# A change to a kernel

A Trainium2 kernel in raw Bass. Each change is traced through the code before it is run; then its result is given, and at the end why.

## The inputs

From the reference program:

~~~python
D_MODEL = 1024
BATCH = 1
SEQ = 256
DEPTH = 2
N_MIXERS = 2
N_A = (DEPTH + N_MIXERS - 1) // N_MIXERS
N_B = DEPTH // N_MIXERS
RWKV_HEAD = 64
RWKV_HEADS = D_MODEL // RWKV_HEAD
D_DECAY_LORA = max(32, int(round(1.8 * D_MODEL ** 0.5 / 32)) * 32)
D_AAA_LORA = max(32, int(round(1.8 * D_MODEL ** 0.5 / 32)) * 32)
D_MV_LORA = max(32, int(round(1.3 * D_MODEL ** 0.5 / 32)) * 32)
D_GATE_LORA = max(32, int(round(0.6 * D_MODEL ** 0.8 / 32)) * 32)
GN_EPS = RWKV_HEAD * 1e-5
ATT_HEADS = 16
ATT_HEAD_DIM = D_MODEL // ATT_HEADS
KV_LATENT = 128
IDX_HEADS = 8
IDX_DIM = 64
TOPK_MAX = 256
TOPK_DIV = 4
Q_BLOCK = 128
DSA_PROJ = ATT_HEADS * ATT_HEAD_DIM + KV_LATENT + IDX_HEADS * IDX_DIM + IDX_DIM + IDX_HEADS
REL_BUCKETS = 32
REL_MAX_DIST = 128
FFN_HIDDEN = -(-8 * D_MODEL // (3 * 256)) * 256
DEEPNORM_ALPHA = (2 * DEPTH) ** 0.25
DEEPNORM_BETA = (8 * DEPTH) ** -0.25
LN_EPS = 1e-5
DEPTH_2 = 4
N_MIXERS_2 = 3
N_FOX_LAYERS = (DEPTH_2 + 2) // 3
def setup_inputs(seed=0):
    out = dict(first_inputs(seed))
    for name, value in second_inputs(seed + 1).items():
        if name != "x":
            out[name + "_2"] = value
    return out
def setup_inputs(seed=0):
    import zlib
    import numpy as np
    out = dict(_drawn_inputs(seed))
    spreads = {}
    factors = {'rwkv_w1': 5.678,
     'rwkv_w2': 6.048,
     'rwkv_a1': 2.706,
     'rwkv_a2': 2.688,
     'rwkv_k_k': 5.525,
     'rwkv_k_a': 3.451,
     'rwkv_lnx_g': 4.338,
     'rwkv_lnx_b': 4.184,
     'dsa_kv_norm': 6.44,
     'fox_q_gain_2': 8.0,
     'fox_k_gain_2': 8.0,
     'gla_o_gain_2': 4.555,
     'gdn_o_gain_2': 5.702}
    for name, (base, spread) in spreads.items():
        noise = np.random.default_rng([zlib.crc32(name.encode()), seed]).standard_normal(out[name].shape)
        drawn = base * np.exp(spread * noise) if base else spread * noise
        out[name] = jnp.asarray(drawn.astype(out[name].dtype))
    for name, factor in factors.items():
        out[name] = (out[name] * factor).astype(out[name].dtype)
    return out
~~~

## The kernel

This version passes the check below. Parts that the changes do not touch are left out, as marked.

~~~python
from contextlib import ExitStack, contextmanager
import numpy as np
import concourse.bass as bass
from concourse import mybir
F32 = mybir.dt.float32
F32R = mybir.dt.float32r
U32 = mybir.dt.uint32
ALU = mybir.AluOpType
ACT = mybir.ActivationFunctionType
AX_X = mybir.AxisListType.X
P = 128
T = 256
NT = T // P
D = 1024
KD = D // P
# ... lines 16 to 53 left out
    where, at = {}, 0
# ... lines 55 to 58 left out
class Core:
    def __init__(self, nc, a, ctx):
# ... lines 61 to 66 left out
        self.at = base
# ... lines 68 to 80 left out
        self.s1 = self.hth_at
        self.s2 = top
        self.ps = ctx.enter_context(nc.psum_tensor("ps", [P, 8, COLS], F32))
# ... lines 84 to 100 left out
    def place(self, name, shape, offset, dt=F32):
        n = int(np.prod(shape[1:])) * 4
        assert offset + n <= 229344, (name, offset, n)
        self.names += 1
        return self.nc.alloc_sbuf_tensor_at(f"{name}_{self.names}", shape, dt, offset=offset)
# ... lines 106 to 113 left out
        at, w = self.where[name]
# ... lines 115 to 133 left out
    def issue(self, sp, upto):
        upto = min(upto, len(self.chunks))
        while self.issued < upto:
# ... lines 137 to 143 left out
            for c0, n in c["cols"]:
                src = c["w"][c["k0"] * P:(c["k0"] + c["nk"]) * P, c0:c0 + n].rearrange("(k p) n -> p k n", p=P)
# ... lines 146 to 174 left out
    def mm_block(self, pe, blk, hi, lo, xh, xl, out, ready=None, stop=True, between=None):
        for i, c in enumerate(blk):
# ... lines 177 to 186 left out
    def mm_tiles(self, pe, blk, hi, lo, xh, xl, out, tail, tile0=None, ready=None, between=None):
        head, tail = blk[:len(blk) - tail], blk[len(blk) - tail:]
        self.mm_block(pe, head, hi, lo, xh, xl, out, ready, stop=False)
        for t in range(NT):
            for i, c in enumerate(tail):
# ... lines 192 to 208 left out
        def sem(what):
            if what not in sems:
                sems[what] = nc.alloc_semaphore(f"{name}_{what}", num=self.numbers.pop(0))
            return sems[what]
# ... lines 213 to 221 left out
        self.eng, self.sem, self.n = eng, sem, 0
# ... lines 223 to 234 left out
    def __init__(self, core, at, items, sums, turn, turn_at=0):
        self.core, self.items = core, items
# ... lines 237 to 240 left out
        core = self.core
# ... lines 242 to 252 left out
        core = self.core
# ... lines 254 to 259 left out
        core = self.core
# ... lines 261 to 266 left out
        core, nb = self.core, COLS // P
# ... lines 268 to 282 left out
def stage_begin(core, items, h):
    nc, a, ps = core.nc, core.a, core.ps
# ... lines 285 to 290 left out
    with core.stage("begin") as (block, sem):
# ... lines 292 to 309 left out
        def _(pe):
# ... lines 311 to 316 left out
            for i, n in enumerate((80, P, 96)):
# ... lines 318 to 332 left out
        def _(act):
# ... lines 334 to 337 left out
            for i, n in enumerate((80, P, 96)):
# ... lines 339 to 362 left out
class Splits:
    def __init__(self, core, names, ahead=None):
        self.core = core
# ... lines 366 to 370 left out
        core.rings = self.hi, self.lo
# ... lines 372 to 374 left out
        self.at = {c["g"]: n for n, c in enumerate(self.chunks)}
        self.done = {"act": taken, "dve": taken}
    def first(self, blk):
# ... lines 378 to 392 left out
        self.core, self.split, self.src = core, split, src
        self.hi, self.lo = core.act_pair()
    def pe(self, pe, sem):
        nc, ps = self.core.nc, self.core.ps
# ... lines 397 to 422 left out
    def __init__(self, core, tag, split, name, src, base=0, gate=None, tmp=None):
        self.core, self.tag, self.split, self.src, self.base, self.gate, self.tmp = core, tag, split, src, base, gate, tmp
# ... lines 425 to 430 left out
    def pe(self, pe, sem, between=None):
        core, s, y = self.core, self.split, self.src
# ... lines 433 to 458 left out
        core, nc = self.core, self.core.nc
# ... lines 460 to 473 left out
class Norm:
    def __init__(self, core, tag, out, name, at):
        self.core, self.tag, self.out, self.job, self.split = core, tag, out, core.jobs[name], out.split
        self.hi, self.lo = core.act_pair()
        self.first = out.split.first(self.job[0])
# ... lines 479 to 491 left out
        core, nc, ps = self.core, self.core.nc, self.core.ps
# ... lines 493 to 498 left out
        core, s = self.core, self.split
# ... lines 500 to 540 left out
class Rms(Norm):
# ... lines 542 to 545 left out
    def pe(self, pe, sem):
        x = self.xdone(sem)
        def first(t, i, j):
# ... lines 549 to 556 left out
        self.out.pe(pe, sem, first)
# ... lines 558 to 562 left out
    def act(self, act, sem):
# ... lines 564 to 566 left out
        self.split.act(act, self.first + 2)
# ... lines 568 to 570 left out
    def dve(self, dve, sem):
# ... lines 572 to 576 left out
        self.split.dve(dve, self.first + 2)
# ... lines 578 to 582 left out
class LnRms(Norm):
    def __init__(self, core, tag, out, name, ln, scale, at, after):
        super().__init__(core, tag, out, name, at + 8192)
        self.ln, self.scale, self.after = ln, scale, after
# ... lines 587 to 603 left out
    def act(self, act, sem):
        self.out.act(act, sem)
        self.split.act(act, self.first + 2)
# ... lines 607 to 611 left out
    def dve(self, dve, sem):
        nc, x = self.core.nc, self.core.x
        def normed(t):
# ... lines 615 to 617 left out
            nc.vector.scalar_tensor_tensor(x[:, t, :], x[:, t, :], self.mv[:, t, 0:1], self.gb[:, 0, :], ALU.subtract, ALU.mult).then_inc(self.s(sem, "xg"), 1)
            dve.wait_ge(self.s(sem, "xg"), t + 1)
# ... lines 620 to 629 left out
        self.split.dve(dve, self.first + 2)
# ... lines 631 to 638 left out
class Ln(Norm):
    def __init__(self, core, tag, out, name, ln, mod, at, after=None):
        super().__init__(core, tag, out, name, at + 16384)
        self.ln, self.mod, self.after = ln, mod, after
# ... lines 643 to 675 left out
    def act(self, act, sem):
# ... lines 677 to 681 left out
        self.split.act(act, self.first + 2)
# ... lines 683 to 689 left out
    def dve(self, dve, sem):
        nc, core = self.core.nc, self.core
        l, i = self.ln
        ml, sh, sc = self.mod
        at = KD * (2 * l + i)
# ... lines 695 to 704 left out
        self.split.dve(dve, self.first + 2)
# ... lines 706 to 708 left out
    def pool(self, pool, sem):
        nc, core = self.core.nc, self.core
# ... lines 711 to 719 left out
        for t in range(NT):
            nc.gpsimd.tensor_tensor(core.x[:, t, :], self.xn[:, t, :], self.gb[:, 0, :], ALU.mult).then_inc(self.s(sem, "xg"), 1)
            pool.wait_ge(self.s(sem, "xg"), t + 1)
            nc.gpsimd.tensor_tensor(core.x[:, t, :], core.x[:, t, :], self.gb[:, 1, :], ALU.add).then_inc(self.s(sem, "xgb"), 1)
class Rest:
    def __init__(self, core, norm, dst, side, scaled, silu=None):
        self.core, self.norm, self.dst, self.side, self.scaled, self.silu = core, norm, dst, side, scaled, silu
# ... lines 727 to 733 left out
        core, s, x = self.core, self.split, self.norm
# ... lines 735 to 741 left out
    def act(self, act, sem):
# ... lines 743 to 745 left out
        at = 0
        for n, blk in enumerate(self.job):
# ... lines 748 to 761 left out
    def dve(self, dve, sem):
        self.norm.dve(dve, sem)
        for n, blk in enumerate(self.job):
# ... lines 765 to 769 left out
class Gated:
    def __init__(self, core, norm, gh, gl, at):
        self.core, self.norm, self.hi, self.lo = core, norm, gh, gl
# ... lines 773 to 787 left out
        core, s, x = self.core, self.split, self.norm
# ... lines 789 to 799 left out
    def act(self, act, sem):
        nc, at = self.core.nc, self.split.first(self.job[0])
# ... lines 802 to 816 left out
    def dve(self, dve, sem):
        nc, at = self.core.nc, self.split.first(self.job[0])
# ... lines 819 to 840 left out
        self.core, self.src, self.banks = core, src, banks
        self.hi, self.lo = core.act_pair()
    def turn(self, pe, sem, t):
        core, nc, ps = self.core, self.core.nc, self.core.ps
# ... lines 845 to 867 left out
        core, s, c, y = self.core, self.split, self.list[m], self.src
# ... lines 869 to 878 left out
    def pe(self, pe, sem, between=None):
# ... lines 880 to 898 left out
def stage_seam(core, before, name, scale, at, dst, side, silu=None, ahead=None):
# ... lines 900 to 934 left out
def stage_ffn(core, l, before, name, dst, side, scale=None, at=None, silu=None, ahead=None, bias=None):
    prev, y = before
    lead = core.s0 + 2 * 22528
    gy = lead + 24832 if at is None else at + 16384 + 256
    gh = core.place("ffn_gh", [P, F // P, T], core.s0, F32R)
    gl = core.place("ffn_gl", [P, F // P, T], core.s0 + 22528, F32R)
    tmp = core.place("gy", [P, D // COLS, NT, COLS], gy)
    split = Splits(core, (prev, f"ffn_in{l}", f"ffn_out{l}", name), ahead)
    out = Out(core, "y", split, prev, Turned(core, split, y), 0, (l, GT1), tmp)
    ln = Ln(core, "m", out, f"ffn_in{l}", (l, 0), (l, SH2, SC2), lead)
    back = Out(core, "z", split, f"ffn_out{l}", Gated(core, ln, gh, gl, gy), 1, (l, GT2), tmp)
    if scale is None:
        norm = Ln(core, "n", back, name, (l, 1), (l + 1, SH1, SC1), lead, ln)
    else:
        norm = LnRms(core, "n", back, name, (l, 1), scale, at, ln)
    body = Rest(core, norm, dst, side, scale is not None, silu)
    with core.stage(f"{prev}_{name}") as (block, sem):
        @block.sync
        def _(sp):
            core.issue(sp, out.job[-1][-1]["g"] + 1)
            sp.wait_ge(sem("y_turn"), KD // 2)
            ln.sync(sp, sem)
            core.issue(sp, back.job[0][0]["g"] + 1)
            norm.sync(sp, sem)
            core.issue(sp, body.job[0][0]["g"] + 1 + NRAW)
            sp.wait_ge(core.used, back.job[-1][-1]["idx"] + 1)
            if bias is not None:
                BiasTable(core).fetch(sp, sem, bias)
            body.run("sync", 0, sp, sem)
            core.issue(sp, body.job[-1][-1]["g"] + 1 + NRAW)
            if bias is not None:
                sp.wait_ge(sem("bias"), 16)
        @block.tensor
        def _(pe):
            body.pe(pe, sem)
        @block.scalar
        def _(act):
            body.act(act, sem)
        @block.vector
        def _(dve):
            body.dve(dve, sem)
        @block.gpsimd
        def _(pool):
            ln.pool(pool, sem)
            body.pool(pool, sem)
def stage_last(core, before):
    prev, mixer = before
    split = Splits(core, (prev,))
    out = OutTiles(core, split, prev, mixer.y)
    core.at_end = True
    with core.stage("last") as (block, sem):
        @block.sync
        def _(sp):
            dst = core.a["out"].rearrange("a (i p) d -> p (a i) d", p=P)
            core.issue(sp, out.job[-1][-1]["g"] + 1)
            for n, t in ((0, 0), (0, 1), (1, 0), (1, 1)):
                cols = slice(n * COLS, n * COLS + COLS)
                sp.wait_ge(out.s(sem, "x"), NT * n + t + 1)
                sp.dma_start(dst[:, t, cols], core.x[:, t, cols]).then_inc(core.stored, 16)
            sp.wait_ge(core.stored, 64)
        @block.tensor
        def _(pe):
            mixer.pe(pe, sem, out)
            out.pe(pe, sem)
        @block.scalar
        def _(act):
            mixer.act(act, sem, split)
            out.act(act, sem)
        @block.vector
        def _(dve):
            mixer.dve(dve, sem, split)
            out.dve(dve, sem)
            out.tile(dve, sem, 0)
            out.tile(dve, sem, 1)
H64 = 16
GN_EPS = 64 * 1e-5
class RwkvMemory:
    def __init__(self, core):
        o = core.s0
        self.r, self.k, self.v, self.lw, self.a, self.g = (
            core.place(n, [P, NT, D], o + 8192 * i) for i, n in enumerate(("r", "k", "v", "lw", "a", "g")))
        self.free = o + 6 * 8192
def mix(core, dve, sem, m, dx, h, xs):
# ... lines 1018 to 1024 stand in the diff
    chunks = [c for blk in job for c in blk]
    per = len(chunks) // 3
    used = lambda n: chunks[n]["idx"] + 1
    hi, lo = core.split_rings()
    xh, xl = core.act_pair()
    part = [slice(q * KG, q * KG + KG) for q in range(2)]
    with core.stage("rwkv_in") as (block, sem):
        def steps(split, taken, operand, mixed):
            for n in range(len(chunks) + NSPL):
                if n % per == 0 and n < len(chunks):
                    mixed(n // per)
                    if n == 0:
                        operand(0, 0)
                        operand(0, 1)
                if n > per and n < len(chunks) and n % per in (1, 2):
                    operand(n // per, n % per - 1)
                if n >= NSPL + 1 and (n - NSPL) % 2 == 1:
                    taken((n - NSPL) // 2)
                if n < len(chunks):
                    split(chunks[n])
        @block.sync
        def _(sp):
            core.issue(sp, NRAW)
            sp.dma_start(w1[:, :, :], a["rwkv_w1"][0].rearrange("(k p) n -> p k n", p=P)).then_inc(sem("low_w"), 16)
            sp.dma_start(a1[:, :, :], a["rwkv_a1"][0].rearrange("(k p) n -> p k n", p=P)).then_inc(sem("low_w"), 16)
            sp.dma_start(g1[:, :, :], a["rwkv_g1"][0].rearrange("(k p) n -> p k n", p=P)).then_inc(sem("low_w"), 16)
            core.issue(sp, chunks[len(chunks) // 2]["g"])
            sp.dma_start(core.con[:, 2 * P:], a["consts"][:, 2 * P:]).then_inc(core.consts, 16)
            core.issue(sp, chunks[-1]["g"] + 1 + NRAW)
            sp.wait_ge(sem("low_w"), 48)
            sp.wait_ge(core.consts, 16)
        @block.tensor
        def _(pe):
            core.keep_warm(12, 3, core.x[:, 0, 0:COLS])
            for n, blk in enumerate(job):
                if n >= 2:
                    pe.wait_ge(sem("taken"), NT * (n - 1))
                ready = (lambda t, k: pe.wait_ge(sem("xlo"), n // 2 * 2 + k // KG)) if n % 2 == 0 else None
                core.mm_block(pe, blk, hi, lo, xh, xl, lambda t: ps[:, 2 * (n % 2) + t, :], ready)
        @block.scalar
        def _(act):
            def operand(i, q):
                act.wait_ge(sem("xs"), KD * i + KG * q + KG)
                if i:
                    act.wait_ge(core.used, used(per * i - 2 + q))
                nc.scalar.copy(xh[:, part[q], :], xs[:, part[q], :]).then_inc(sem("xhi"), 1)
            def taken(n):
                act.wait_ge(core.used, used(2 * n + 1))
                for t in range(NT):
                    dst = (m.r, m.k, m.v)[n // 2][:, t, n % 2 * COLS:n % 2 * COLS + COLS]
                    nc.scalar.copy(dst, ps[:, 2 * (n % 2) + t, :]).then_inc(sem("taken"), 1)
            steps(lambda c: core.split_hi(act, hi, c), taken, operand, lambda i: None)
        @block.vector
        def _(dve):
            nc.vector.tensor_scalar(dx[:, :, 0:1], h[:, :, 0:1], -1.0, None, ALU.mult).then_inc(sem("diff"), 1)
            nc.vector.tensor_tensor(dx[:, :, 1:T], h[:, :, 0:T - 1], h[:, :, 1:T], ALU.subtract).then_inc(sem("diff"), 1)
            dve.wait_ge(sem("diff"), 2)
            def mixed(i):
                if i:
                    dve.wait_ge(sem("xhi"), 2 * i)
                    dve.wait_ge(sem("xlo"), 2 * i)
                mix(core, dve, sem, i if i < 3 else 4, dx, h, xs)
            def operand(i, q):
                dve.wait_ge(sem("xhi"), 2 * i + q + 1)
                if i:
                    dve.wait_ge(core.used, used(per * i - 2 + q))
# ... lines 1091 to 1111 stand in the diff
        def _(sp):
            def load(dst, src):
                sp.dma_start(dst, src).then_inc(sem("weights"), 16)
            for i, n in enumerate(("rwkv_k_k", "rwkv_k_a")):
                sp.dma_start(rows[:, i, :], a[n].broadcast_to([P, D])).then_inc(sem("rows"), 16)
            sp.dma_start(rows[:, 2, :], a["rwkv_r_k"].rearrange("a h j -> a (h j)").broadcast_to([P, D])).then_inc(sem("rows"), 16)
            load(w2[0:64, :], a["rwkv_w2"][0])
            load(w2[64:65, :], a["rwkv_w0"])
            load(a2[0:64, :], a["rwkv_a2"][0])
            load(a2[64:65, :], a["rwkv_a0"])
            load(g2[:, 0, :], a["rwkv_g2"][0, 0:P])
            load(g2[0:32, 1, :], a["rwkv_g2"][0, P:160])
            core.issue_mod(sp, items)
# ... lines 1125 to 1133 stand in the diff
            nc.vector.reduce_sum(st[:, 0:32], by_head(scr), axis=AX_X).then_inc(sem("n2"), 1)
            dve.wait_ge(sem("n2"), 2)
            nc.vector.tensor_scalar(st[:, 32:64], st[:, 0:32], 1e-24, None, ALU.max).then_inc(sem("n2"), 1)
            dve.wait_ge(sem("rn"), 1)
            nc.vector.tensor_tensor(by_head(kk), by_head(kk), bc_in(st[:, 32:64], 64), ALU.mult).then_inc(sem("kk_done"), 1)
            dve.wait_ge(sem("up_out"), 4)
            link = Link(dve, sem("dve"))
            link(nc.vector.scalar_tensor_tensor(scr[:, :, :], m.a[:, :, :], -1.0, bc_out(rows[:, 1, :], NT), ALU.add, ALU.mult))
            link(nc.vector.scalar_tensor_tensor(flat(m.k), flat(scr), 1.0, flat(m.k), ALU.add, ALU.mult))
# ... lines 1143 to 1157 stand in the diff
            for i in range(3):
                pe.wait_ge(sem("low"), (1, 2, 4)[i])
                for t in range(NT):
                    tok = slice(t * P, t * P + P)
                    for c in range(2):
                        u = i * 4 + t * 2 + c
                        if u >= 4:
                            pe.wait_ge(sem("up_out"), u - 3)
                        out = ps[:, 4 + u % 4, :]
                        cols = slice(c * COLS, c * COLS + COLS)
                        if i < 2:
                            r = nc.tensor.matmul(out, low[0:65, i, 0, tok], (a2, w2)[i][0:65, cols], start=True, stop=True)
                        else:
                            nc.tensor.matmul(out, low[:, 2, 0, tok], g2[:, 0, cols], start=True, stop=False)
                            r = nc.tensor.matmul(out, low[0:32, 2, 1, tok], g2[0:32, 1, cols], start=False, stop=True)
                        r.then_inc(sem("up"), 1)
                if i == 1:
                    ada.pe_turn(pe, sem, 0)
                    ada.pe_sums(pe, sem, 1)
            ada.pe_turn(pe, sem, 1)
        @block.scalar
# ... lines 1179 to 1187 stand in the diff
            for u in range(12):
                i, t, c = u // 4, u // 2 % 2, u % 2
                act.wait_ge(sem("up"), u + 1)
                dst = (m.a, m.lw, m.g)[i][:, t, c * COLS:c * COLS + COLS]
                nc.scalar.activation(dst, ps[:, 4 + u % 4, :], ACT.Copy if i == 2 else ACT.Sigmoid).then_inc(sem("up_out"), 1)
                if u == 7:
                    ada.act_part(act, sem, 1)
        @block.gpsimd
        def _(pool):
            pool.wait_ge(sem("rows"), 48)
            nc.gpsimd.tensor_tensor(kk[:, :, :], m.k[:, :, :], bc_out(rows[:, 0, :], NT), ALU.mult).then_inc(sem("kk"), 1)
            pool.wait_ge(sem("n2"), 3)
            nc.gpsimd.tensor_tensor(st[:, 32:64], st[:, 32:64], core.c("mhalf")[:, 0:32], ALU.pow).then_inc(sem("rn"), 1)
            pool.wait_ge(sem("up_out"), 8)
            nc.gpsimd.tensor_scalar(m.lw[:, :, :], m.lw[:, :, :], -float(np.exp(-0.5)), 1.0, ALU.mult, ALU.mult).then_inc(sem("lw"), 1)
def stage_rwkv_prepare(core, m, w, items):
    nc, a, ps = core.nc, core.a, core.ps
    kk, ep, en, ex, scr = w["kk"], w["ep"], w["en"], w["ex"], w["scr"]
    R, K, A = m.r, m.k, m.a
    flat = lambda x: x[:, :, :].rearrange("p i d -> p (i d)")
    ada = Ada(core, w["ada_at"], items, 1, 2)
    with core.stage("rwkv_prepare") as (block, sem):
        @block.sync
        def _(sp):
            core.issue_mod(sp, items)
        @block.tensor
        def _(pe):
            for t in range(NT):
                for i, tri in enumerate(("cum_in", "cum_ex")):
                    for c in range(2):
                        r = nc.tensor.matmul(ps[:, 4 * t + 2 * i + c, :], core.c(tri), m.lw[:, t, c * COLS:c * COLS + COLS],
                                             start=True, stop=True)
                    r.then_inc(sem("cum"), 1)
            pe.wait_ge(sem("exps"), 2)
            for k in range(KD):
                nc.tensor.matmul(ps[:, 0, k:k + 1], m.lw[:, 0, k * P:k * P + P], core.c("half1"), start=True, stop=False)
                r = nc.tensor.matmul(ps[:, 0, k:k + 1], m.lw[:, 1, k * P:k * P + P], core.c("half0"), start=False, stop=True)
            r.then_inc(sem("across"), 1)
            pe.wait_ge(sem("exps"), 3)
            for n in range(len(items)):
                ada.pe_sums(pe, sem, n)
                ada.pe_turn(pe, sem, n)
        @block.scalar
        def _(act):
            act.wait_ge(sem("cum"), 2)
            for t in range(NT):
                act.wait_ge(sem("cum"), 2 * t + 2)
                c_in = ps[:, 4 * t:4 * t + 2, :].rearrange("p a b -> p (a b)")
                c_ex = ps[:, 4 * t + 2:4 * t + 4, :].rearrange("p a b -> p (a b)")
                nc.scalar.activation(ep[:, t, :], c_in, ACT.Exp).then_inc(sem("exps"), 1)
                nc.scalar.activation(en[:, t, :], c_in, ACT.Exp, scale=-1.0).then_inc(sem("exps"), 1)
                nc.scalar.activation(ex[:, t, :], c_ex, ACT.Exp).then_inc(sem("exps"), 1)
            act.wait_ge(sem("across"), 1)
            nc.scalar.activation(w["across"][:, :], ps[:, 0, 0:KD], ACT.Exp).then_inc(sem("across_e"), 1)
            for n in range(len(items)):
                ada.act_part(act, sem, n)
        @block.gpsimd
        def _(pool):
            for t in range(NT):
                nc.gpsimd.tensor_tensor(A[:, t, :], A[:, t, :], kk[:, t, :], ALU.mult).then_inc(sem("kka"), 1)
        @block.vector
        def _(dve):
            link = Link(dve, sem("dve"))
            link(nc.vector.tensor_tensor(flat(scr), flat(R), flat(K), ALU.mult))
            link(nc.vector.tensor_tensor(scr[:, :, :], scr[:, :, :], bc_out(w["rows"][:, 2, :], NT), ALU.mult))
            link(nc.vector.reduce_sum(w["bonus"][:, :], scr[:, :, :].rearrange("p i (h j) -> p (i h) j", j=64), axis=AX_X))
            for t in range(NT):
                dve.wait_ge(sem("exps"), 3 * t + 3)
                dve.wait_ge(sem("kka"), t + 1)
                nc.vector.tensor_tensor(R[:, t, :], R[:, t, :], ep[:, t, :], ALU.mult).then_inc(sem("out"), 1)
                nc.vector.tensor_tensor(K[:, t, :], K[:, t, :], en[:, t, :], ALU.mult).then_inc(sem("out"), 1)
                nc.vector.tensor_tensor(A[:, t, :], A[:, t, :], en[:, t, :], ALU.mult).then_inc(sem("out"), 1)
                nc.vector.scalar_tensor_tensor(kk[:, t, :], kk[:, t, :], -1.0, ex[:, t, :], ALU.mult, ALU.mult).then_inc(sem("out"), 1)
            ada.dve_cols(dve, sem)
class MidMemory:
    def __init__(self, core, m, w):
        at, top = m.free, w["top"]
        self.gram = core.place("gram", [P, 2 * H64, 2 * P], at)
        at += 32768
        self.turned = core.place("turned", [P, 2 * NT, KD, 2, P], at)
        self.up = core.place("up", [P, 2 * H64, P], at + 8192)
        self.low = core.place("low", [P, 2 * H64, 96], at + 24576)
# ... lines 1270 to 1273 left out
        assert at + 4096 + 1024 <= w["ada_at"] and w["ada_at"] + 4096 <= top
# ... lines 1275 to 1280 left out
def stage_rwkv_mid(core, m, w, items):
    nc, ps = core.nc, core.ps
    mm = MidMemory(core, m, w)
    gram, turned, kgram, low, up, state = mm.gram, mm.turned, mm.kgram, mm.low, mm.up, mm.state
    Y, rows, bvg, gl = m.r, w["rows"], mm.bvg, m.g
    rhs = (m.a[:, 1, :], m.k[:, 1, :])
    ada = Ada(core, w["ada_at"], items, 6, 7)
# ... lines 1288 to 1299 left out
    with core.stage("rwkv_mid") as (block, sem):
        @block.sync
        def _(sp):
            table.load(sp, sem)
            for i, n in enumerate(("rwkv_lnx_g", "rwkv_lnx_b")):
# ... lines 1305 to 1308 left out
        def _(pe):
# ... lines 1310 to 1318 left out
            def turn(u):
# ... lines 1320 to 1322 left out
                for i, src in enumerate((w["kk"], m.r, m.a, m.k)):
# ... lines 1324 to 1363 left out
                    pe.wait_ge(sem("low"), q)
# ... lines 1365 to 1368 left out
                pe.wait_ge(sem("low"), q + 1)
# ... lines 1370 to 1455 left out
            pe.wait_ge(sem("low"), 4)
# ... lines 1457 to 1476 left out
        def _(act):
# ... lines 1478 to 1486 left out
                nc.scalar.copy(low[:, 8 * q:8 * q + 8, :], ps[:, 0:2, :].rearrange("p b (i t) -> p (b i) t", t=P)[:, :, 0:96]).then_inc(sem("low"), 1)
# ... lines 1488 to 1505 left out
            for u, (t, p) in enumerate(units):
# ... lines 1507 to 1511 left out
            for u, (t, p) in enumerate(units):
# ... lines 1513 to 1517 left out
                if u % 4 == 1 and u >= 5:
                    q = u // 4 - 1
                    act.wait_ge(sem("kv"), 4 * q + 4)
                    for i, dst in enumerate((rhs[rounds[q][0]][:, half(q % 2)], Y[:, rounds[q][0], half(q % 2)])):
# ... lines 1522 to 1525 left out
            for i, dst in enumerate((rhs[1][:, half(1)], Y[:, 1, half(1)])):
# ... lines 1527 to 1612 left out
                    v.tensor_copy(up[b:b + 32, th, b + 32:b + 64], heads8(2 + 2 * g)[32 * i:32 * i + 32, :, 32 * i:32 * i + 32]).then_inc(sem("up5"), 1)
            def level6(q):
                dve.wait_ge(sem("up6_mm"), q + 1)
                v.tensor_copy(up[0:64, 8 * q:8 * q + 8, 64:P], heads8(2 + 2 * (q % 2))[0:64, :, :]).then_inc(sem("up6"), 1)
            def y(q):
                t, r_ = rounds[q]
                if q == 0:
                    dve.wait_ge(sem("kv_out"), 8)
                dve.wait_ge(sem("y_mm"), q + 1)
                v.tensor_tensor(Y[:, t, half(r_)], Y[:, t, half(r_)], ps[:, r_, :], ALU.add).then_inc(sem("y"), 1)
            def next_state(r_):
                dve.wait_ge(sem("state_mm"), r_ + 1)
                for i in range(2):
                    ch = slice(64 * i, 64 * i + 64)
                    v.tensor_tensor(state[ch, 4 * r_:4 * r_ + 4, 64 * i:64 * i + 64],
                                    ps[ch, r_, :].rearrange("p (q i) -> p q i", i=P)[:, :, 64 * i:64 * i + 64],
                                    bc_in(w["across"][ch, 4 * r_:4 * r_ + 4], 64), ALU.mult).then_inc(sem("state"), 1)
            def right(r_):
                dve.wait_ge(sem("rhs_mm"), r_ + 1)
                v.tensor_tensor(rhs[1][:, half(r_)], rhs[1][:, half(r_)], ps[:, r_, :], ALU.add).then_inc(sem("rhs"), 1)
            def centre(q):
                t, r_ = rounds[q]
                dve.wait_ge(sem("y"), q + 1)
                yh = by_head(Y[:, t, half(r_)])
                v.reduce_sum(mean(q), yh, axis=AX_X).then_inc(sem("mean"), 1)
                dve.wait_ge(sem("mean"), q + 1)
                v.scalar_tensor_tensor(yh, bc_in(mean(q), 64), -1.0 / 64, yh, ALU.mult, ALU.add).then_inc(sem("centred"), 1)
            def variance(q):
                dve.wait_ge(sem("square"), q + 1)
                v.reduce_sum(var(q), by_head(mm.square[:, q % 2, :]), axis=AX_X).then_inc(sem("var_sum"), 1)
                dve.wait_ge(sem("var_sum"), q + 1)
                v.tensor_scalar(var(q), var(q), 1.0 / 64, GN_EPS, ALU.mult, ALU.add).then_inc(sem("var"), 1)
            def gated(q):
                t, r_ = rounds[q]
                out = Y[:, t, half(r_)]
                dve.wait_ge(sem("rstd"), q + 1)
                dve.wait_ge(sem("square"), q + 1)
                v.tensor_tensor(by_head(out), by_head(out), bc_in(var(q), 64), ALU.mult).then_inc(sem("out"), 1)
                if q == 0:
                    dve.wait_ge(sem("gl"), 1)
                dve.wait_ge(sem("out"), 3 * q + 1)
                v.tensor_tensor(out, out, gl[:, t, half(r_)], ALU.mult).then_inc(sem("out"), 1)
                dve.wait_ge(sem("out"), 3 * q + 2)
                v.tensor_tensor(out, out, bvg[:, t, half(r_)], ALU.add).then_inc(sem("out"), 1)
            level5(0)
            level5(1)
            level6(0)
            level6(1)
            level5(2)
            level5(3)
            y(0)
            y(1)
            centre(0)
            centre(1)
            dve.wait_ge(sem("state_zero"), 1)
            next_state(0)
            next_state(1)
            level6(2)
            level6(3)
            right(0)
            right(1)
            variance(0)
            variance(1)
            gated(0)
            y(2)
            centre(2)
            y(3)
            centre(3)
            gated(1)
            variance(2)
            variance(3)
            gated(2)
            gated(3)
            ada.dve_cols(dve, sem)
def rwkv(core, first, later):
    m = RwkvMemory(core)
    h = core.place("h", [P, KD, T], m.free)
    dx = core.place("dx", [P, KD, T], m.free + 8192)
    xs = core.place("xs", [P, KD, T], m.free + 16384)
    low_at = m.free + 24576
# ... lines 1693 to 1701 stand in the diff
        w[name] = core.place(name, shape, at)
        at += -(-int(np.prod(shape[1:])) * 4 // 32) * 32
    w["top"] = at = core.s2 - 20992
    put("kk", [P, NT, D])
    put("st", [P, 64])
    put("bonus", [P, 32])
# ... lines 1708 to 1714 stand in the diff
    stage_rwkv_prepare(core, m, w, later[2:4])
    stage_rwkv_mid(core, m, w, later[4:])
    return "rwkv_out", m.r
AH = 16
LAT = 128
IH = 8
TOPK = 64
DSA_N = D + LAT + IH * 64 + 64 + IH
TAKEN = -3.0e38
ROW = 384
class BiasTable:
    def __init__(self, core):
        self.core = core
        self.u, self.relb = core.gates[0:AH, 0:ROW], core.gates[0:32, ROW:ROW + AH]
    def load(self, sp, sem):
        sp.dma_start(self.relb, self.core.a["rel_bias"]).then_inc(sem("relb"), 16)
    def pe(self, pe, sem):
        pe.wait_ge(sem("relb"), 16)
        self.core.nc.tensor.matmul(self.core.ps[0:AH, 7, 0:ROW], self.relb, self.core.c("buckets", 32)[:, 0:ROW],
                                   start=True, stop=True).then_inc(sem("u_mm"), 1)
    def act(self, act, sem):
        act.wait_ge(sem("u_mm"), 1)
        self.core.nc.scalar.copy(self.u, self.core.ps[0:AH, 7, 0:ROW]).then_inc(sem("u"), 1)
    def store(self, pool, sem):
        a, gpsimd = self.core.a, self.core.nc.gpsimd
        pool.wait_ge(sem("u"), 1)
        gpsimd.dma_start(a["bias_row"], self.u).then_inc(sem("row"), 16)
        pool.wait_ge(sem("row"), 16)
        gpsimd.dma_start(a["bias_rows"], a["bias_row"].unsqueeze(1).broadcast_to([AH, P, ROW])).then_inc(sem("row_copies"), 16)
    def fetch(self, sp, sem, bias):
        src = bass.AP(tensor=self.core.a["bias_rows"].tensor, offset=P - 1, ap=[[ROW - 1, P], [P * ROW, AH], [1, T]])
        sp.dma_start(bias[:, :, :], src).then_inc(sem("bias"), 16)
def stage_dsa_prepare(core, w, items):
    nc, a, ps = core.nc, core.a, core.ps
    proj, st, ckv, kdup = w["proj"], w["st"], w["ckv"], w["kdup"]
    kvn = w["kvn"]
    c_kv, c_qi, c_ki, c_wi = D, D + LAT, D + LAT + IH * 64, D + LAT + IH * 64 + 64
    ada = Ada(core, w["ada_at"], items, 7, 0)
    with core.stage("dsa_prepare") as (block, sem):
        @block.sync
        def _(sp):
            sp.dma_start(kvn[:, :], a["dsa_kv_norm"].broadcast_to([P, LAT])).then_inc(sem("kvn"), 16)
            sp.dma_start(w["uk"][:, :, :], a["dsa_w_uk"][0].rearrange("(k two) d c -> (two d) k c", two=2)).then_inc(sem("uk"), 16)
            sp.dma_start(w["uv"][:, :, :], a["dsa_w_uv"][0].rearrange("h c d -> c h d")).then_inc(sem("uk"), 16)
            core.issue_mod(sp, items)
            sp.wait_ge(sem("uk"), 32)
        @block.tensor
        def _(pe):
            blocks_ = [(proj, k * P) for k in range(KD)] + [(proj, c_qi + k * P) for k in range(4)]
            for b in range(7):
                if b >= 6:
                    ada.pe_sums(pe, sem, 0)
                    pe.wait_ge(sem("ckv"), 2)
                    pe.wait_ge(sem("kdup"), 4)
                for j in range(2):
                    for t in range(NT):
                        out = ps[:, b, j * T + t * P:j * T + t * P + P]
                        if b < 6:
                            src, c0 = blocks_[2 * b + j]
                            r = nc.tensor.transpose(out, src[:, t, c0:c0 + P], core.c("ident"))
                        else:
                            r = nc.tensor.transpose(out, (kdup, ckv)[j][:, t, :], core.c("ident"))
                r.then_inc(sem("turn"), 1)
            pe.wait_ge(sem("out"), 1)
            ada.pe_turn(pe, sem, 0)
        @block.scalar
        def _(act):
            for t in range(NT):
                nc.scalar.activation(ckv[:, t, :], proj[:, t, c_kv:c_kv + LAT], ACT.Square, accum_out=st[:, t:t + 1]).then_inc(sem("ss"), 1)
            for t in range(NT):
                for j in range(2):
                    nc.scalar.copy(kdup[:, t, 64 * j:64 * j + 64], proj[:, t, c_ki:c_ki + 64]).then_inc(sem("kdup"), 1)
            for b in range(7):
                act.wait_ge(sem("turn"), b + 1)
                frm = ps[:, b, :].rearrange("p (k t) -> p k t", t=T)
                if b < 4:
                    nc.scalar.activation(w["qt"][:, 2 * b:2 * b + 2, :], frm, ACT.Copy, scale=64 ** -0.5).then_inc(sem("out"), 1)
                elif b < 6:
                    nc.scalar.copy(w["qit"][:, 2 * b - 8:2 * b - 6, :], frm).then_inc(sem("out"), 1)
                else:
# ... lines 1795 to 1814 left out
def stage_dsa_select(core, w, items):
    nc, ps = core.nc, core.ps
    score, relu, work, top, sel = w["score"], w["relu"], w["work"], w["top"], w["sel"]
    ada = Ada(core, w["ada_at"], items, 0, 1)
# ... lines 1819 to 1883 left out
def stage_dsa_attend(core, w, items):
    nc, ps = core.nc, core.ps
    lg, bm, mx, sm, pt, ol, o = w["lg"], w["bm"], w["mx"], w["sm"], w["pt"], w["ol"], w["o"]
    units = [(t, g) for t in range(NT) for g in range(4)]
    ada = Ada(core, w["ada_at"], items, 5, 7, T)
    with core.stage("dsa_attend") as (block, sem):
# ... lines 1890 to 1912 left out
        def _(pe):
            logits(pe, 0)
            for n, (t, g) in enumerate(units):
# ... lines 1916 to 1937 left out
        def _(pool):
            for n, (t, g) in enumerate(units):
# ... lines 1940 to 1945 left out
        def _(dve):
# ... lines 1947 to 1970 left out
            for n, (t, g) in enumerate(units):
# ... lines 1972 to 2003 left out
def dsa(core, later, before):
    at = core.s0
# ... lines 2006 to 2016 left out
    at = keep
# ... lines 2018 to 2024 left out
    w["ada_at"] = at
    assert at + 4096 <= core.s2
    stage_dsa_prepare(core, w, later[0:1])
    w["ada_at"] = core.s0
    stage_dsa_select(core, w, later[1:5])
    at = part
# ... lines 2031 to 2033 left out
    stage_dsa_attend(core, w, later[5:])
# ... lines 2035 to 2038 left out
    nc, a, ps = core.nc, core.a, core.ps
# ... lines 2040 to 2161 left out
class FoxMix(Mixer):
    def __init__(self, core, w):
        self.core, self.w = core, w
# ... lines 2165 to 2171 left out
        at = j * nk
# ... lines 2173 to 2181 left out
        core, t = self.core, self.units[n][0]
# ... lines 2183 to 2222 left out
    def act(self, act, sem, split):
# ... lines 2224 to 2226 left out
        for n, (t, g) in enumerate(self.units):
# ... lines 2228 to 2282 left out
def fox(core, layer, i, before):
    at = core.s0
# ... lines 2285 to 2292 left out
    for n, name in enumerate("qkvz"):
# ... lines 2294 to 2303 left out
    assert at + SOURCE_BYTES <= core.s1
# ... lines 2305 to 2310 left out
    assert at <= core.s1
# ... lines 2312 to 2316 left out
    nc, a, ps = core.nc, core.a, core.ps
# ... lines 2318 to 2420 left out
        self.core, self.w = core, w
# ... lines 2422 to 2426 left out
            r = self.core.nc.tensor.matmul(out, w["at"][:, t, h, :], w["v"][:, t, h * LV:h * LV + LV], start=True, stop=not t)
# ... lines 2428 to 2431 left out
        nc, ps, w = self.core.nc, self.core.ps, self.w
# ... lines 2433 to 2441 left out
        pe.wait_ge(sem("at"), 1)
        self.values(pe, sem, 0)
        pe.wait_ge(sem("at"), 2)
# ... lines 2445 to 2455 left out
        nc, ps, w = self.core.nc, self.core.ps, self.w
# ... lines 2457 to 2468 left out
        nc, ps, w = self.core.nc, self.core.ps, self.w
# ... lines 2470 to 2482 left out
        nc.vector.memset(w["at"][:, :, :, :], 0.0).then_inc(sem("zero"), 1)
# ... lines 2484 to 2487 left out
                                      ps[:, t, :].rearrange("p (h t) -> p h t", t=P)).then_inc(sem("at"), 1)
# ... lines 2489 to 2510 left out
def gla(core, layer, i, before):
    at = core.s0
# ... lines 2513 to 2520 left out
    c0 = 0
    for name, n in (("gl", 16), ("q", COLS), ("k", COLS), ("v", D), ("z", D)):
        w[name] = proj[:, :, c0:c0 + n]
        c0 += n
# ... lines 2525 to 2531 left out
    assert at + SOURCE_BYTES <= core.s1
    scale = core.cols[:, NORM_W + layer * KD:NORM_W + layer * KD + KD]
    stage_seam(core, before, f"gla_in{i}", scale, at, dst, gla_sides(core, w, i), 16 + 2 * COLS + D, f"gla_out{i}")
    at = part
    for name, shape in (("at", [P, NT, LH, P]), ("state", [P, LH, LV]), ("sq", [P, NT, LH, LV]), ("st", [P, 16])):
        put(name, shape)
    assert at <= core.s1
    return f"gla_out{i}", GlaMix(core, w)
QH = 4
# ... lines 2541 to 2544 left out
def gdn_sides(core, w, i):
    nc, ps = core.nc, core.ps
# ... lines 2547 to 2600 left out
    def step(eng, c, first, last):
        def fn(e, sem):
            if c > 0 and last[0] is silu:
                silu(e, sem, c - 1)
            if c < 2:
                first(e, sem, c)
# ... lines 2607 to 2610 left out
        before = side.get((eng, n))
# ... lines 2612 to 2663 left out
            nc.tensor.matmul(ps[:, 7, 16 + 8 * t:24 + 8 * t], core.c("after"), g[:, t, :], start=True, stop=True)
# ... lines 2665 to 2678 left out
        add = nc.gpsimd.tensor_tensor
# ... lines 2680 to 2732 left out
    before = side["pe", 2]
    side["pe", 2] = lambda pe, sem: (cums(pe, sem), before(pe, sem))
    first = side["act", 2]
    side["act", 2] = lambda act, sem: (decays(act, sem), first(act, sem))
# ... lines 2737 to 2744 left out
class GdnMemory:
    def __init__(self, core, at):
# ... lines 2747 to 2755 left out
        assert at + VH * (T + 3) * 4 <= core.s1 - 16384
# ... lines 2757 to 2760 left out
        assert at <= core.s1
        at = core.s1
        self.low = put("low", [P, NT * VH, 96])
        self.x = [put("inv_x", [P, VH, 64]) for _ in range(2)]
        self.kq = put("kq", [P, NT, COLS])
        assert at <= core.hi_at
        at = core.lo_at
# ... lines 2768 to 2771 left out
        assert at <= core.lo_at + 2 * 8192
        at = core.lo_at + 2 * 8192
        self.low4 = put("low4", [P, NT * VH, P])
        assert at <= core.s2
class GdnMix(Mixer):
    def __init__(self, core, w, at):
        self.core, self.w, self.mm = core, w, GdnMemory(core, at)
        self.y = Tiles(core, w["o"], (0, 4))
    def pe(self, pe, sem, out):
        core, nc, ps, w, mm = self.core, self.core.nc, self.core.ps, self.w, self.mm
        qkt, am, qk, up, low, u = mm.qkt, w["am"], w["qk"], mm.up, mm.low, w["u"]
        tok = lambda t: slice(t * P, t * P + P)
        odd = lambda ap: ap.rearrange("p (c two s) -> p c two s", two=2, s=32)[:, :, 1, :]
        def turn(s, t, bank):
            for h in range(QH):
                c0 = (s * QH + h) * P
                r = nc.tensor.transpose(ps[:, bank, h * P:h * P + P], u[:, t, c0:c0 + P], core.c("ident"))
# ... lines 2789 to 2793 left out
        def value_turn(b):
# ... lines 2795 to 2798 left out
            for j in range(2):
                for t in range(NT):
                    c0 = D + (2 * b + j) * P
                    r = nc.tensor.transpose(ps[:, b % 2, j * T + t * P:j * T + t * P + P], u[:, t, c0:c0 + P], core.c("ident"))
# ... lines 2803 to 2943 left out
        core, nc, ps, w, mm = self.core, self.core.nc, self.core.ps, self.w, self.mm
# ... lines 2945 to 2947 left out
        qkt, up, low, u, z = mm.qkt, mm.up, mm.low, w["u"], w["z"]
# ... lines 2949 to 3021 left out
    def dve(self, dve, sem, split):
        core, nc, ps, w, mm = self.core, self.core.nc, self.core.ps, self.w, self.mm
# ... lines 3024 to 3027 left out
        am, up, low, z, o, st = w["am"], mm.up, mm.low, w["z"], w["o"], w["st"]
# ... lines 3029 to 3031 left out
        first, second = core.c("halves")[:, 0:1], core.c("halves")[:, 1:2]
# ... lines 3033 to 3046 left out
        v.scalar_tensor_tensor(lt[:, :, :], wide[:, :, low16], first, lt[:, :, :], ALU.mult, ALU.add).then_inc(sem("g_lt"), 1)
# ... lines 3048 to 3056 left out
        v.tensor_scalar(wide[:, :, low16], inv[:, :, :], first, None, ALU.mult).then_inc(sem("g_spread"), 1)
# ... lines 3058 to 3128 left out
        core, nc, ps, w, mm = self.core, self.core.nc, self.core.ps, self.w, self.mm
# ... lines 3130 to 3153 left out
def gdn(core, layer, i, before):
    at = core.s0
# ... lines 3156 to 3162 left out
    c0 = 0
    for name, n in (("ab", 2 * VH), ("u", CONV_N), ("z", VH * P)):
        w[name] = proj[:, :, c0:c0 + n]
        c0 += n
# ... lines 3167 to 3179 left out
    assert at + SOURCE_BYTES <= core.s1
    scale = core.cols[:, NORM_W + layer * KD:NORM_W + layer * KD + KD]
    w["diag"] = core.place("diag", [P, VH, 4, P], core.s1 - 16384)
    assert at + SOURCE_BYTES <= core.s1 - 16384
# ... lines 3184 to 3187 left out
def blocks(n, at=0):
# ... lines 3189 to 3191 left out
def in_blocks(n):
    tail, w = n % COLS, in_width(n)
    first = [[(n - tail, tail), (0, w - tail)]]
    return first + [[(at - tail, min(w, n - at))] for at in range(w, n, w)]
# ... lines 3196 to 3198 left out
        core.mod[l, b] = core.jobs[f"ada{l}"][-1]
def plan_weights(core, first, later, last):
# ... lines 3201 to 3205 left out
    plan_mod(core, first)
    for i, n in enumerate("rkv"):
        core.plan(f"rwkv_{n}", a["rwkv_w_rkv"][0, i], blocks(D))
    plan_mod(core, later)
# ... lines 3210 to 3220 left out
def program(nc, a):
    with ExitStack() as ctx:
        core = Core(nc, a, ctx)
        mod = [(l, n) for l in range(2) for n in range(6 * D // COLS)]
        first, later, last = mod[0:4], mod[4:17], mod[17:]
        plan_weights(core, first, later, last)
        before = rwkv(core, first, later)
        before = dsa(core, last, before)
# ... lines 3229 to 3256 left out
~~~

## The check

Each version is built for the chip and then run in the instruction-level simulator with its race detector on. The run must end, and the outputs must be finite and agree with the reference within bounds. A version can fail by a data race, a semaphore race, a deadlock, NaN or inf, wrong values, a read of memory that it has not written, or a refusal by the build. The simulator fills memory that was never written with NaN and refuses most reads of bytes that still belong to an earlier tile.

## Change 1, to the kernel above

~~~diff
--- before.py
+++ after.py
@@ -1018,7 +1018,7 @@
     for k in range(KD):
         mu = core.cols[:, MU + m * KD + k:MU + m * KD + k + 1]
         core.nc.vector.scalar_tensor_tensor(xs[:, k, :], dx[:, k, :], mu, h[:, k, :], ALU.mult, ALU.add).then_inc(sem("xs"), 1)
-def stage_rwkv_in(core, m, h, dx, xs, low_w):
+def stage_rwkv_in(core, m, h, dx, xs, xw, low_w):
     nc, a, ps = core.nc, core.a, core.ps
     w1, a1, g1 = low_w
     job = [blk for n in "rkv" for blk in core.jobs[f"rwkv_{n}"]]
@@ -1091,21 +1091,21 @@
                 nc.vector.tensor_tensor(xl[:, part[q], :], xs[:, part[q], :], xh[:, part[q], :].bitcast(F32), ALU.subtract).then_inc(sem("xlo"), 1)
             steps(lambda c: core.split_lo(dve, hi, lo, c), lambda n: None, operand, mixed)
             mixed(3)
-def stage_rwkv_lora(core, m, w, h, dx, xs, low_w, at, items):
+            mix(core, dve, sem, 3, dx, h, xw)
+def stage_rwkv_lora(core, m, w, h, dx, xs, xw, low_w, at, items):
     nc, a, ps = core.nc, core.a, core.ps
     w1, a1, g1 = low_w
     kk, rows, st = w["kk"], w["rows"], w["st"]
     flat = lambda x: x[:, :, :].rearrange("p i d -> p (i d)")
     by_head = lambda x: x[:, :, :].rearrange("p i (h j) -> p (i h) j", j=64)
-    xs = [xs, core.place("xs2", [P, KD, T], at)]
-    at += 8192
     w2 = core.place("w2", [65, D], at)
     a2 = core.place("a2", [65, D], at + 4096)
     g2 = core.place("g2", [P, 2, D], at + 8192)
     at += 16384
     low = core.place("low", [P, 3, 2, T], at)
     scr = core.place("scr", [P, NT, D], at + 6144)
-    assert at + 6144 + 8192 <= w["ada_at"]
+    xg = core.place("xs_gate", [P, KD, T], at + 6144 + 8192)
+    assert at + 6144 + 2 * 8192 <= w["ada_at"]
     ada = Ada(core, w["ada_at"], items, 3, 0, T)
     with core.stage("rwkv_lora") as (block, sem):
         @block.sync
@@ -1125,9 +1125,7 @@
         @block.vector
         def _(dve):
             nc.vector.memset(low[64:65, 0:2, 0, :], 1.0).then_inc(sem("ones"), 1)
-            mix(core, dve, sem, 3, dx, h, xs[1])
-            dve.wait_ge(sem("down"), 1)
-            mix(core, dve, sem, 5, dx, h, xs[0])
+            mix(core, dve, sem, 5, dx, h, xg)
             dve.wait_ge(sem("kk"), 1)
             nc.vector.tensor_tensor(flat(scr), flat(kk), flat(kk), ALU.mult).then_inc(sem("n2"), 1)
             dve.wait_ge(sem("n2"), 1)
@@ -1143,15 +1141,16 @@
             ada.dve_cols(dve, sem)
         @block.tensor
         def _(pe):
-            first = [(a1, 0, 64), (w1, 0, 64), (g1, 0, P), (g1, P, 32)]
-            for i in range(3):
-                if i:
-                    pe.wait_ge(sem("xs"), KD * i)
-                for j, (down, c0, n) in enumerate(first[i:i + 1] if i < 2 else first[2:4]):
-                    for k in range(KD):
-                        r = nc.tensor.matmul(ps[0:n, i, j * T:j * T + T], down[:, k, c0:c0 + n], xs[i % 2][:, k, :],
-                                             start=(k == 0), stop=(k == KD - 1))
-                r.then_inc(sem("down"), 1)
+            for k in range(KD):
+                nc.tensor.matmul(ps[0:64, 0, 0:T], a1[:, k, :], xs[:, k, :], start=(k == 0), stop=(k == KD - 1))
+                r = nc.tensor.matmul(ps[64:P, 1, 0:T], w1[:, k, :], xw[:, k, :], start=(k == 0), stop=(k == KD - 1))
+            r.then_inc(sem("down"), 1)
+            pe.wait_ge(sem("xs"), KD)
+            for j, (c0, n) in enumerate(((0, P), (P, 32))):
+                for k in range(KD):
+                    r = nc.tensor.matmul(ps[0:n, 2, j * T:j * T + T], g1[:, k, c0:c0 + n], xg[:, k, :],
+                                         start=(k == 0), stop=(k == KD - 1))
+            r.then_inc(sem("down"), 1)
             ada.pe_sums(pe, sem, 0)
             pe.wait_ge(sem("ones"), 1)
             pe.wait_ge(sem("weights"), 16 * 6)
@@ -1179,9 +1178,8 @@
         def _(act):
             act.wait_ge(sem("down"), 1)
             nc.scalar.copy(low[0:64, 0, 0, :], ps[0:64, 0, 0:T]).then_inc(sem("low"), 1)
+            nc.scalar.activation(low[0:64, 1, 0, :], ps[64:P, 1, 0:T], ACT.Tanh).then_inc(sem("low"), 1)
             act.wait_ge(sem("down"), 2)
-            nc.scalar.activation(low[0:64, 1, 0, :], ps[0:64, 1, 0:T], ACT.Tanh).then_inc(sem("low"), 1)
-            act.wait_ge(sem("down"), 3)
             nc.scalar.activation(low[:, 2, 0, :], ps[:, 2, 0:T], ACT.Sigmoid).then_inc(sem("low"), 1)
             nc.scalar.activation(low[0:32, 2, 1, :], ps[0:32, 2, T:2 * T], ACT.Sigmoid).then_inc(sem("low"), 1)
             ada.act_part(act, sem, 0)
@@ -1693,9 +1691,11 @@
     low_w = (core.place("w1", [P, KD, 64], low_at), core.place("a1", [P, KD, 64], low_at + 2048),
              core.place("g1", [P, KD, 160], low_at + 4096))
     low_at += 4096 + 5120
+    xw = core.place("xs_decay", [P, KD, T], low_at)
+    low_at += 8192
     assert low_at <= core.s1
     stage_begin(core, first, h)
-    stage_rwkv_in(core, m, h, dx, xs, low_w)
+    stage_rwkv_in(core, m, h, dx, xs, xw, low_w)
     w = {}
     def put(name, shape):
         nonlocal at
@@ -1708,7 +1708,7 @@
     put("across", [P, KD])
     w["rows_at"], w["ada_at"] = at, w["top"] - 4096
     put("rows", [P, 3, D])
-    stage_rwkv_lora(core, m, w, h, dx, xs, low_w, low_at, later[0:2])
+    stage_rwkv_lora(core, m, w, h, dx, xs, xw, low_w, low_at, later[0:2])
     at = m.free
     for n in ("ep", "en", "ex", "scr"):
         put(n, [P, NT, D])
~~~

### Trace

1. The diff, hunk by hunk.
   - `stage_rwkv_in` gains parameter `xw`.
   - The end of its vector body gains `mix(core, dve, sem, 3, dx, h, xw)`, eight more `xs` increments.
   - `stage_rwkv_lora` loses the list `[xs, xs2]`, gains `xg` after `scr`, and its space assert grows by 8192.
   - Its vector body drops mix 3 and the wait on `down`; mix 5 goes into `xg`.
   - Its tensor body interleaves the a1 group (bank 0, partitions 0:64) with the w1 group (bank 1, partitions 64:128), then runs g1 in bank 2; `down` ends at 2, not 3.
   - Its scalar body runs Tanh from `ps[64:P, 1, 0:T]` after `down` 1.
   - `rwkv` places `xw` of 8192 bytes at `low_at`; the calls pass it on.

2. Do the new increments disturb `xs` waits in `rwkv_in`? `operand` on the scalar engine waits for `KD * i + KG * q + KG`; with KD = 8 and two parts, the values are 4, 8 for i=0, 12, 16 for i=1, and 20, 24 for i=2. The vector engine raises 1..8, 9..16, 17..24, then 25..32 in `mixed(3)`, then 33..40. Every increment comes from the same engine, and all waits sit at or below 24. The last eight cannot meet an earlier wait, since they follow in that queue. Nothing is miscounted.

3. May mix 3 write `xw` without a wait? It reads `h` and `dx`; `dx` was completed by `dve.wait_ge(sem("diff"), 2)` at the body's start. The buffer `xw` has no reader in this stage. `mixed(3)` before it still waits `xhi` 6 and `xlo` 6 before overwriting `xs`, and `xw` is disjoint from `xs`. The access closes on distinct addresses.

4. Who writes what the first lora matmuls read? `a1` with `xs`: `mixed(3)` passes `i if i < 3 else 4`, so `xs` holds mix 4, the operand that the old `xs[0]` gave a1. `w1` with `xw`: mix 3, formerly `xs[1]`. `g1` with `xg`: mix 5. The pairing is kept. Neither `xs` nor `xw` has a wait in lora, so both rest on the boundary between stages. The stage manager's lines are left out; the earlier version read `xs[0]`, `w1` and `a1` across the same boundary, and `h` and `dx` as well, so the same printed dependence carries `xw`.

5. Addresses. `m.free` is s0+49152. `h`, `dx`, `xs` run to +73728; w1 and a1 (2048 each) and g1 (5120) run to s0+82944. `xw` occupies s0+82944 to s0+91136. Before, `xs2` sat at that same low_at in lora and `at += 8192` followed; now `low_at` already includes it. So `w2` still starts at s0+91136, `low` at s0+107520, `scr` at s0+113664, ending s0+121856. `xg` takes s0+121856 to s0+130048. The names kk, st, bonus, across and rows are placed from `core.s2 - 20992`, and `ada_at` is 4096 below; the new assert keeps `xg` under it. Does `xw` meet a ring in `rwkv_in`? The assert `low_at <= core.s1` excludes it.

6. Do the two asserts hold? s0, s1 and s2 come from left-out lines, so s1-s0 >= 91136 and ada_at-s0 >= 130048 cannot be formed exactly. Printed bounds: MidMemory's `low` ends 32768+24576+12288 past `m.free`, s0+118784, with more behind it under `ada_at`. This neither proves nor disproves the new asserts. A build refusal remains the residual risk.

7. PSUM. Group a1: k=0 starts bank 0, k=7 stops. Group w1: k=0 starts bank 1 on quadrants 2 and 3. They alternate, so two accumulations are open together; does one start clear the other's bits? The Trainium skill's PSUM page limits the clearing to one bank and the quadrants written; here both bank and quadrants differ. The output at partition 64 sets the column tile, and the TensorE page allows start partitions 0/32/64/96. w1 gives 64 columns, filling 64:128 exactly.

8. One `down` increment rides on the w1 matmul at k=7. Does it cover a1's k=7, issued just before? The TensorE page states that matmuls complete in program order, including those in different tiles. The scalar engine may therefore read both banks at `down` 1. It reads bank 0 and bank 1 while the tensor engine goes to bank 2 and then `ada.pe_sums` at bank 3 (Ada's sums argument); no shared bank. The later `ada.pe_turn` on bank 0 at column T comes after the `low` waits of 1 and 2, which follow the ACT reads.

9. Tanh reads partitions 64:128 and writes `low[0:64, 1, 0, :]`. Both are 64 lanes, both start on quadrants, and ACT may read PSUM and write SBUF. The Trainium skill does not say that input and output starts must match; its vector page treats start quadrants of input and output separately. Destination rows 0:64 do not touch row 64, filled by the ones memset.

10. Counts afterwards. `low`: copy 1, tanh 2, two sigmoids 3 and 4, all on the scalar queue; the tensor waits `(1, 2, 4)[i]` still match a, w, g. `down`: a1/w1 gives 1, g1 gives 2; the scalar waits are 1 and 2. The last `r` of the g1 loop is j=1, k=7, after the j=0 group in the same bank with disjoint columns 0:256 and 256:512; the first group has finished, so its cleared bits do not matter.

11. The removed `dve.wait_ge(sem("down"), 1)` protected `xs[0]` from being overwritten under a1. Mix 5 now writes `xg`, which no earlier lora instruction reads. The tensor wait `xs` >= 8 equals the eight increments of mix 5, the stage's only mix. No cycle: vector mix 5 needs nothing, tensor needs it, scalar needs tensor. The `kk` wait follows as before.

12. Weighing: order, operands, counts and banks close. The riskiest new access is the unguarded read of `xw`, closed by the stage boundary that already carries `xs`, with the interleaved groups closed by separate banks and quadrants. The unseen space margin is what could still turn this into a refusal. The forecast is a pass.

Verdict before the run: it passes the check (chance of passing: 83 in 100).

### Result

The version passed the check. It also gave the right result on a Trainium2 chip.

## Why change 1 passed

A near version failed with a data race:

~~~text
RaceCondition: Single-core race (core 0)
WRITE(a2_30_831) without proper synchronization with prior op WRITE(xs_gate_28_829) which is DVE instruction #70, but this WRITE is only synchronized with DVE instructions through #68. The current op is SDMA packets on HWDGE queue of SP (qSPDynamicHW) engines 0,1,2,3,4,5,6,7,8,9,10,11,12,13,14,15 (#42 on engine 0).
[cut]
~~~

From that version to this one:

~~~diff
--- before.py
+++ after.py
@@ -1099,5 +1099,4 @@
     flat = lambda x: x[:, :, :].rearrange("p i d -> p (i d)")
     by_head = lambda x: x[:, :, :].rearrange("p i (h j) -> p (i h) j", j=64)
-    xg = core.place("xs_gate", [P, KD, T], core.s1)
     w2 = core.place("w2", [65, D], at)
     a2 = core.place("a2", [65, D], at + 4096)
@@ -1106,5 +1105,6 @@
     low = core.place("low", [P, 3, 2, T], at)
     scr = core.place("scr", [P, NT, D], at + 6144)
-    assert at + 6144 + 8192 <= w["ada_at"]
+    xg = core.place("xs_gate", [P, KD, T], at + 6144 + 8192)
+    assert at + 6144 + 2 * 8192 <= w["ada_at"]
     ada = Ada(core, w["ada_at"], items, 3, 0, T)
     with core.stage("rwkv_lora") as (block, sem):
~~~

The easiest break is `xg`, which mix 5 fills on the vector queue while SP loads weights with no wait on that queue.

In the near version, `xg` stood at `core.s1`. The message names `WRITE(a2_30_831)`, issued from SP's queue, against `WRITE(xs_gate_28_829)`, DVE instruction #70, with synchronization only through #68. So `a2` and `xs_gate` shared bytes: `load(a2[0:64, :], a["rwkv_a2"][0])` or the `a2[64:65, :]` load (the message does not say which) met one of the eight writes of `mix(core, dve, sem, 5, dx, h, xg)`.

The numbers agree. `w2` starts at `low_at`, s0+91136, and `a2` fills s0+95232 to s0+99328. `assert low_at <= core.s1` puts s1 at or above s0+91136, and the overlap puts it below s0+99328.

The passing line is `xg = core.place("xs_gate", [P, KD, T], at + 6144 + 8192)`. It begins where `scr` ends, at s0+121856, past `w2`, `a2`, `g2` and `low`. `assert at + 6144 + 2 * 8192 <= w["ada_at"]` keeps it below `ada_at`. The loads then need no wait against mix 5.

The rule is in the message and the code: unordered writes to shared bytes race.

The trace in hindsight. The forecast was right. Step 5 decided it: `xg` gets s0+121856 to s0+130048, clear of `w2`, `a2`, `g2`, `low` and `scr`. Its sums recount correctly.

Step 12 ranked the `xw` read as riskiest; the near version's run shows the placement of `xg` to be the sensitive point, and the trace never set it against the unwaited weight loads.

The stage boundary (steps 4 and 12), the space margin (step 6) and the claim in step 5 that `assert low_at <= core.s1` keeps `xw` off the rings rested on left-out lines. `xg` against rings above s1 was not examined. The result settles the space margin and the simulator's ordering; the chip run gave the right result for the Tanh that moves partitions 64:128 to 0:64.

To carry over. When a change gives a vector result a new fixed-address buffer, lay its byte range beside every buffer that unwaited DMA loads fill in the same stage, not only beside the space limit.
